# A change to a kernel

A Trainium2 kernel in raw Bass. Each change is traced through the code before it is run; then its result is given, and at the end why.

## The inputs

From the reference program:

~~~python
D_MODEL = 1024
BATCH = 1
SEQ = 256
DEPTH = 2
RET_WIDTH = D_MODEL // 2
RET_HEAD_DIM = 64
RET_HEADS = RET_WIDTH // RET_HEAD_DIM
DIFF_WIDTH = D_MODEL - RET_WIDTH
DIFF_HEAD_DIM = 64
DIFF_V_DIM = 2 * DIFF_HEAD_DIM
DIFF_HEADS = DIFF_WIDTH // DIFF_V_DIM
MIX_WIDTH = RET_WIDTH + DIFF_WIDTH
D_IN_PROJ = 4 * RET_WIDTH + 3 * DIFF_WIDTH
D_FF = -(-8 * D_MODEL // (3 * 256)) * 256
CHUNK = 128
Q_BLOCK = 128
EPS = 1e-6
MIX_WIDTH_2 = D_MODEL
GROUP_WIDTH = MIX_WIDTH_2 // 4
MIX_HEAD_DIM = 64
MIX_HEADS = MIX_WIDTH_2 // MIX_HEAD_DIM
SC_WIDTH = GROUP_WIDTH
SC_KERNEL = 3
MLA_HEADS = 4
MLA_NOPE = 64
MLA_ROPE = 32
MLA_V = GROUP_WIDTH // MLA_HEADS
MLA_Q_RANK = 256
MLA_KV_RANK = 128
ROPE_THETA = 10000.0
CF_WIDTH = GROUP_WIDTH
CF_KERNEL = 31
SWA_Q_HEADS = 4
SWA_KV_HEADS = 2
SWA_HEAD_DIM = GROUP_WIDTH // SWA_Q_HEADS
WINDOW = 128
PEER_HEADS = 8
PEER_NKEYS = 128
PEER_EXPERTS = PEER_NKEYS * PEER_NKEYS
PEER_QDIM = 256
PEER_HALF = PEER_QDIM // 2
PEER_TOPK = 16
def setup_inputs(seed=0):
    out = dict(first_inputs(seed))
    for name, value in second_inputs(seed + 1).items():
        if name != "x":
            out[name + "_2"] = value
    return out
def setup_inputs(seed=0):
    import zlib
    import numpy as np
    out = dict(_drawn_inputs(seed))
    spreads = {}
    factors = {'ret_norm_g': 3.207,
     'dq_norm_g': 3.043,
     'dk_norm_g': 2.896,
     'diff_norm_g': 2.78,
     'mla_q_norm_2': 8.0,
     'mla_kv_norm_2': 7.001,
     'cf_dw_b_2': 4.803,
     'cf_ln_g_2': 7.205,
     'cf_ln_b_2': 6.94,
     'swa_sinks_2': 8.0,
     'mix_norm_g_2': 4.957}
    for name, (base, spread) in spreads.items():
        noise = np.random.default_rng([zlib.crc32(name.encode()), seed]).standard_normal(out[name].shape)
        drawn = base * np.exp(spread * noise) if base else spread * noise
        out[name] = __import__('jax').numpy.asarray(drawn.astype(out[name].dtype))
    for name, factor in factors.items():
        out[name] = (out[name] * factor).astype(out[name].dtype)
    return out
~~~

## The kernel

This version passes the check below. Parts that the changes do not touch are left out, as marked.

~~~python
from contextlib import ExitStack
import numpy as np
import concourse.bass as bass
from concourse import mybir
F32 = mybir.dt.float32
F32R = mybir.dt.float32r
BF16 = mybir.dt.bfloat16
U32 = mybir.dt.uint32
I32 = mybir.dt.int32
ALU = mybir.AluOpType
ACT = mybir.ActivationFunctionType
AX_X = mybir.AxisListType.X
P = 128
DEPTH = 2
SEQ = 256
D = 1024
TT = SEQ // P
DT = D // P
# ... lines 19 to 23 left out
ALPHA = (2 * DEPTH) ** 0.25
# ... lines 25 to 29 left out
AH = 4
# ... lines 31 to 49 left out
PAIR_ROW = 2 * D
# ... lines 51 to 70 left out
NTH_RAW = [RAW_HOME[:c].count(RAW_HOME[c]) for c in range(N2)]
RAW_BEFORE = [max((k for k in range(c) if RAW_HOME[k] == RAW_HOME[c]), default=None) for c in range(N2)]
PARK_FREE = N2_MIX + 6
FIRST_LAP = (0, 1, 2, 3, 4, 5, 7, 8, 9, 0, 1, 2, 3, 4, 5, 6)
LAP = (7, 8, 9, 0, 1, 2, 3, 4, 5, 6)
FIRST_PICKS = (0, 1, TOP // 2)
# ... lines 77 to 82 stand in the diff
SMALL2 = dict(uq=2 * AH * QK, ukv=512)
def low_parts(c):
    return c + 1 - len([k for k in DVE_LOW if k <= c])
def spans(fields):
    out, at = {}, 0
    for k, n in fields.items():
# ... lines 89 to 91 left out
class Banks:
    def __init__(self, plan):
        self.index, self.slot, self.held, self.nth, self.chunks = {}, {}, {}, {}, {}
        count, chunks, latest = {}, 0, {}
        for at, (name, who, n) in enumerate(plan):
# ... lines 97 to 99 left out
            if isinstance(who, str):
                count[who] = count.get(who, 0) + 1
                self.index[name] = len(self.index)
                self.nth[name] = (who, count[who])
            else:
                self.nth[name] = who
# ... lines 106 to 146 left out
def two_blocks_kernel(nc, x_in, pos_in, stream, col1, row1, col2, row2, small2, sub2, inv_in, table, out):
    r1, NR1 = spans(ROW1)
    r2, NR2 = spans(ROW2)
    c2, NC2 = spans(COL2)
    m2, NM2 = spans(SMALL2)
    with ExitStack() as ctx:
        def sb(name, shape, dt=F32):
# ... lines 154 to 160 stand in the diff
        ident = sb("ident", [P, P])
        iota_k = sb("iota_k", [P, NK])
        distances = sb("distances", [P, 3, 3 * P])
        rel, after, before = distances[:, 0], distances[:, 1], distances[:, 2]
        absd = sb("absd", [P, 3 * P])
        causal = sb("causal", [P, 3 * P])
# ... lines 167 to 172 stand in the diff
        invf, pos_f, pos_i = trig[:, 0:16], trig[:, 16:18], trig[:, 18:20].bitcast(I32)
        angle = trig[:, 20:52].rearrange("p (t f) -> p t f", t=TT)
        turns = trig[:, 52:116].rearrange("p (b t f) -> p b t f", b=2, t=TT)
        turn_n = trig[:, 116:180].rearrange("p (b t f) -> p b t f", b=2, t=TT)
        eps1 = sb("eps1", [P, 1])
# ... lines 178 to 187 left out
        with ExitStack() as until_rows:
            def split_sb(name, shape):
                return until_rows.enter_context(nc.sbuf_tensor(name, shape, F32R))
# ... lines 191 to 215 left out
        xn = carve(TT, D)
# ... lines 217 to 260 left out
        mix2 = carve(TT, D)
# ... lines 262 to 350 left out
        ypre = rs[:, 0].rearrange("p h k n -> p (h k n)").rearrange("p (t d) -> p t d", t=TT)
        bn3 = st3[:, 0:24].rearrange("p (t c s) -> p t c s", t=TT, c=2)
        mv3 = st3[:, 24:28].rearrange("p (t s) -> p t s", t=TT)
        std3, rstd3 = st3[:, 28:30], st3[:, 30:32]
        ps = ctx.enter_context(nc.psum_tensor("ps", [P, 8, 512], F32))
        FF_BANK = 6
        acc = [ps[:, i, :] for i in range(4)]
        def probs(k):
            return acc[2 + k // 2 % 2].rearrange("p (t c) -> p t c", t=TT) if k % 2 else prob[:, k % 4]
# ... lines 360 to 365 left out
        mask_ready = sem("mask_ready")
# ... lines 367 to 370 left out
        out_done = sem("out_done")
# ... lines 372 to 428 left out
        tile_ready = sem("tile_ready")
# ... lines 430 to 432 left out
        def bank(banks, name):
            return ps[:, 4 + banks.slot[name], :]
# ... lines 435 to 438 left out
        def take_bank(eng, banks, name):
            eng.wait_ge(bank_full, banks.index[name] + 1)
            return bank(banks, name)
        def after_emptied(eng, banks, name):
            who, n = banks.nth[name]
# ... lines 444 to 450 left out
            def settle(self):
                self.eng.wait_ge(self.s, self.n)
# ... lines 453 to 458 left out
        def low_part_made(eng, c):
            if c in DVE_LOW:
                eng.wait_ge(dve_lo_ready, DVE_LOW.index(c) + 1)
# ... lines 462 to 465 left out
        def _(sp):
            def load(c, slot):
                sp.dma_start(raws_at[slot], stream[c]).then_inc(w_ready[slot], 16)
            def load_layer1(base, n, slots, params):
                for dst, src in params:
                    sp.dma_start(dst, src).then_inc(par_ready, 16)
                head = slots + n % slots
                for c in range(EARLY, head):
                    if c >= slots:
                        sp.wait_ge(lo_ready, c - slots + 1)
                    load(base + c, c % slots)
                with sp.Fori(0, (n - head) // slots) as i:
                    for k in range(slots):
                        sp.wait_ge(lo_ready, i * slots + (head + k - slots + 1))
# ... lines 480 to 483 left out
            def load_layer2(base, params, late):
                for c in range(EARLY, N2):
                    if RAW_BEFORE[c] is not None:
                        low_part_made(sp, RAW_BEFORE[c])
                    if RAW_HOME[c] == RAW2:
                        sp.wait_ge(w_used, PARK_FREE)
                    if c == RAW2 - 1:
                        sp.wait_ge(mask_ready, MASKS)
                    load(base + c, RAW_HOME[c])
                    if c == PARAMS_AT:
                        for dst, src in params:
                            sp.dma_start(dst, src).then_inc(par_ready, 16)
                    if c == LATE_AT:
                        for dst, src in late:
                            sp.dma_start(dst, src).then_inc(late_ready, 16)
            def turn(n, chunks, low, following, rows=0):
                sp.wait_ge(hi_ready, chunks)
                sp.wait_ge(lo_ready, low)
                if rows and following is not None:
                    sp.wait_ge(dots_ready, rows)
                sp.sem_inc(first, 1)
                sp.wait_ge(first, 1)
                sp.sem_clear(range(w_ready[0].num, w_ready[-1].num + 1))
                if following is not None:
                    load_early(following)
                for s in arrived.values():
                    sp.wait_ge(s, n)
                sp.sem_inc(first, 1)
                sp.wait_ge(first, 2)
                sp.sem_clear(range(first.num, last.num + 1))
                sp.sem_inc(opened, 1)
            with nc.allow_non_contiguous_dma(reason="256 positions"):
                sp.dma_start(pos_i, pos_in.rearrange("(t p) -> p t", p=P)).then_inc(setup_in, 16)
            sp.dma_start(invf, inv_in.partition_broadcast(P)).then_inc(setup_in, 16)
            sp.dma_start(x_res[:], x_in.rearrange("(t p) d -> p t d", p=P)).then_inc(x_loaded, 16)
            load_early(0)
            sp.wait_ge(x_loaded, 16)
            sp.sem_inc(opened, 1)
# ... lines 522 to 541 stand in the diff
        def _(pe):
            class Stream:
                def __init__(self, slots, narrow, made):
                    self.slots, self.narrow, self.made, self.c, self.owed, self.fresh = slots, narrow, made, 0, 0, None
                def rows(self, d):
                    if self.fresh is not None and d % 2 == 0:
# ... lines 548 to 556 left out
                def mm(self, o, lhsT, rhs, start, stop, signal=None):
                    ins = nc.tensor.matmul(o, lhsT, rhs, start=start, stop=stop)
                    if signal is not None:
                        ins.then_inc(signal, 1)
                    elif self.owed:
                        ins.then_inc(w_used, self.owed)
                        self.owed = 0
                    return ins
                def mm3(self, o, a, b, start, stop, signal=None):
                    self.mm(o, a[0], b[0], start, False)
                    self.mm(o, a[0], b[1], False, False)
                    return self.mm(o, a[1], b[0], False, stop, signal)
# ... lines 569 to 571 left out
            ALL = slice(None)
            def transpose_rows(w, banks, name, src, rows, also=None):
                bs = [open_bank(pe, banks, f"{name}{i}") for i in range(4)]
                for t in range(TT):
# ... lines 576 to 579 left out
                    for i in range(4):
                        for k in range(2):
                            f = 2 * i + k
                            ins = nc.tensor.transpose(bs[i][:, k * SEQ + t * P:k * SEQ + (t + 1) * P],
                                                      src[:, t, f * P:(f + 1) * P], ident[:])
# ... lines 585 to 597 left out
            def token_group(w, outs, signal, halfway=None):
                for c in range(DT // 2):
# ... lines 600 to 603 left out
                    for t in range(TT):
                        for k in range(2):
                            d = 2 * c + k
                            end = d == DT - 1
                            w.mm3(outs[t], part(hT, ALL, d, slice(t * P, (t + 1) * P)), part(ww, ALL, k), d == 0, end,
                                  signal if end else None)
                    w.owed += 1
            def hidden_blocks(w, n, ups, unroll, at_bank):
# ... lines 612 to 617 left out
                def way_in(at, i, parity, owed):
                    o = ps[:, at_bank + parity, :]
# ... lines 620 to 627 left out
                def way_out(at, i, parity, u, owed, start, stop):
# ... lines 629 to 631 left out
                    for t in range(TT):
                        for c in range(2):
                            end = t == TT - 1 and c == 1
                            w.mm3(acc[2 * t + c], (hidw_hi[:, parity, t * P:(t + 1) * P], hidw_lo[:, parity, t * P:(t + 1) * P]),
                                  part(ww, ALL, slice(c * 512, (c + 1) * 512)), start, stop,
# ... lines 637 to 652 left out
            def block1():
# ... lines 654 to 656 left out
                for k in range(2):
                    token_group(w, [acc[2 * k + t] for t in range(TT)], dqk_full)
# ... lines 659 to 664 left out
                def turned(h):
                    b = open_bank(pe, B, f"dT{h}")
                    for k in range(2):
                        for t in range(TT):
                            ins = nc.tensor.transpose(b[:, k * SEQ + t * P:k * SEQ + (t + 1) * P],
                                                      dqk[:, t, k, h * P:(h + 1) * P], ident[:])
                    ins.then_inc(bank_full, 1)
                def diff_scores(k):
# ... lines 673 to 675 left out
                    r = slice(64 * m, 64 * m + 64)
                    for t in range(TT):
                        w.mm(b[:, t * SEQ:(t + 1) * SEQ], dqkT[r, h, 0, t * P:(t + 1) * P], dqkT[r, h, 1, :],
# ... lines 679 to 693 left out
                def ret_scores(p):
                    for h in (2 * p, 2 * p + 1):
                        b = open_bank(pe, B, f"S{h}")
                        r = slice(64 * (h % 2), 64 * (h % 2) + 64)
                        for s in range(TT):
                            w.mm(b[:, s * SEQ:(s + 1) * SEQ], rqkT[r, 4 + p, s * P:(s + 1) * P], rqkT[r, p, :],
                                 True, True, bank_full if s else None)
                def ret_out(p):
                    for h in (2 * p, 2 * p + 1):
                        after_emptied(pe, B, f"S{h}")
                        for t in range(TT):
                            for s in range(TT):
                                end = h == RH - 1 and t == TT - 1 and s == TT - 1
                                w.mm(acc[t][:, h * 64:(h + 1) * 64], scored(h)[:, s, t * P:(t + 1) * P],
# ... lines 708 to 718 left out
                def attn_turned(h):
                    b = open_bank(pe, B, f"aT{h}")
                    pe.wait_ge(attn_ready, TT * (h + 1))
                    for s in range(TT):
                        for t in range(TT):
                            ins = nc.tensor.transpose(b[:, s * SEQ + t * P:s * SEQ + (t + 1) * P],
                                                      attn(h, t)[:, s * P:(s + 1) * P], ident[:])
                    ins.then_inc(bank_full, 1)
                def diff_out(h):
                    after_emptied(pe, B, f"aT{h}")
                    for t in range(TT):
                        for s in range(TT):
                            end = h == DH - 1 and t == TT - 1 and s == TT - 1
                            w.mm(sums[t][:, h * P:(h + 1) * P], attnT[:, h % 2, s, t * P:(t + 1) * P],
# ... lines 733 to 741 left out
                def mix_turned(half, ready, n):
                    at = (2 * half, 2 * half + 1)
                    bs = [open_bank(pe, B, f"mT{i}") for i in at]
                    for t in range(TT):
                        pe.wait_ge(ready, n + t + 1)
                        for i, b in zip(at, bs):
                            for k in range(2):
                                f = 2 * i + k
                                ins = nc.tensor.transpose(b[:, k * SEQ + t * P:k * SEQ + (t + 1) * P],
                                                          mix[:, t, f * P:(f + 1) * P], ident[:])
# ... lines 752 to 756 left out
                def way_out(c, g):
                    ww = [x.rearrange("p (d c) -> p d c", d=2) for x in w.take()]
                    after_emptied(pe, B, f"mT{g}")
                    for t in range(TT):
                        for k in range(2):
                            first_part, last_part = g == 0 and k == 0, g == DT // 2 - 1 and k == 1
                            w.mm3(acc[2 * t + c], part(hT, ALL, 2 * g + k, slice(t * P, (t + 1) * P)), part(ww, ALL, k),
# ... lines 764 to 776 left out
            def block2():
                B = banks2
                w = Stream(PAIR2, N2_NARROW, lambda c: low_part_made(pe, c))
                transpose_rows(w, B, "xT", x_res, None)
# ... lines 781 to 798 left out
                for k in range(2):
                    for t in range(TT):
                        ins = nc.tensor.transpose(b[:, k * SEQ + t * P:k * SEQ + (t + 1) * P],
                                                  mtok[:, t, k * P:(k + 1) * P], ident[:])
                ins.then_inc(bank_full, 1)
                b = open_bank(pe, B, "ckvT")
                for t in range(TT):
                    ins = nc.tensor.transpose(b[:, t * P:(t + 1) * P], mtok[:, t, 2 * P:3 * P], ident[:])
# ... lines 807 to 809 left out
                for t in range(TT):
                    ins = nc.tensor.transpose(b[:, t * 32:(t + 1) * 32], krf[:, t * P:(t + 1) * P], ident[0:32, 0:32])
                ins.then_inc(bank_full, 1)
                project("scc")
                def scores(name, keys):
                    b = open_bank(pe, B, name)
                    for t in range(TT):
                        lhsT, rhs = keys(t)
                        n = (t + 1) * P
                        w.mm(b[:, t * SEQ:t * SEQ + n], lhsT, rhs[:, 0:n], True, True, bank_full if t else None)
                after_emptied(pe, B, "swk")
                for h in range(AH):
                    r = slice(64 * (h // 2), 64 * (h // 2) + 64)
                    scores(f"ws{h}", lambda t: (swqk[r, h % 2, t * P:(t + 1) * P], swqk[r, 2, :]))
                pe.wait_ge(late_ready, 32)
                uq = small_sb[:, slice(*m2["uq"])].rearrange("p (k c) -> p k c", k=2)
                after_emptied(pe, B, "cqT")
                for t in range(TT):
                    b = open_bank(pe, B, f"uq{t}")
                    for k in range(2):
                        w.mm(b[:, 0:AH * QK], cqT[:, k, t * P:(t + 1) * P], uq[:, k, :], k == 0, k == 1,
                             bank_full if k else None)
                after_emptied(pe, B, "ckvT")
                for t in range(TT):
                    b = open_bank(pe, B, f"kv{t}")
                    w.mm(b, ckvT[:, t * P:(t + 1) * P], small_sb[:, slice(*m2["ukv"])], True, True, bank_full)
                project("sch")
                def attend(k0, name, values, sums, between):
                    def outs(h):
                        after_emptied(pe, B, f"{name}{h}")
                        for t in range(TT):
                            for s in range(t + 1):
                                end = h == AH - 1 and t == TT - 1 and s == t
                                w.mm(sums[:, t * SEQ + h * 64:t * SEQ + (h + 1) * 64], probT[:, h % 2, t + s, :],
                                     values(s, h), s == 0, s == t, out_full if end else None)
                    for h in range(AH):
                        b = open_bank(pe, B, f"{name}{h}")
                        pe.wait_ge(exp_ready, k0 + h + 1)
                        for t in range(TT):
                            for s in range(t + 1):
                                ins = nc.tensor.transpose(b[:, (t + s) * P:(t + s + 1) * P],
                                                          prob2[:, (k0 + h) % 4, t, s * P:(s + 1) * P], ident[:])
# ... lines 852 to 857 left out
                def group_means():
                    b = open_bank(pe, B, "scn")
                    pe.wait_ge(sc_squared, 1)
                    for t in range(TT):
                        for k in range(2):
                            at = 2 * (2 * t + k)
                            w.mm(b[:, at:at + 2], sc_sq[:, k, t * P:(t + 1) * P], group_mean[:, 0:P:64], True, True,
                                 bank_full if t and k else None)
                def group_scales():
                    b = open_bank(pe, B, "scr")
                    pe.wait_ge(sc_rooted, 1)
                    for k in range(2):
                        for t in range(TT):
                            x = sc_std[:, t, k * P:(k + 1) * P]
                            ins = nc.tensor.transpose(b[:, k * SEQ + t * P:k * SEQ + (t + 1) * P], x, ident[:])
                    ins.then_inc(bank_full, 1)
                def mix_transposes(name, g, n):
                    b = open_bank(pe, B, name)
                    pe.wait_ge(mixnorm_ready, n)
                    for t in range(TT):
                        for k in range(2):
                            ins = nc.tensor.transpose(b[:, k * SEQ + t * P:k * SEQ + (t + 1) * P],
                                                      mix2[:, t, (2 * g + k) * P:(2 * g + k + 1) * P], ident[:])
# ... lines 881 to 884 left out
                def mix_out(c, g):
                    ww = [x.rearrange("p (d c) -> p d c", d=2) for x in w.take()]
                    for t in range(TT):
                        for k in range(2):
                            first_part, last_part = g == SC and k == 0, g == MLA and k == 1
                            w.mm3(acc[2 * t + c], part(hT, ALL, 2 * g + k, slice(t * P, (t + 1) * P)), part(ww, ALL, k),
# ... lines 891 to 893 left out
                attend(0, "wT", lambda s, h: mtok[:, s, 384 + 64 * (h // 2):448 + 64 * (h // 2)], acc[1], {2: group_means})
                group_scales()
                pe.wait_ge(rope_ready, 1)
                for h in range(AH):
                    b = open_bank(pe, B, f"kT{h}")
                    for k, src in ((0, qtok), (1, kcat)):
                        for t in range(TT):
                            ins = nc.tensor.transpose(b[0:QK, k * SEQ + t * P:k * SEQ + (t + 1) * P],
                                                      src[:, t, h, :], ident[:])
# ... lines 903 to 910 left out
                for t in range(TT):
                    for k in range(2):
                        ins = nc.tensor.transpose(b[:, t * SEQ + k * P:t * SEQ + (k + 1) * P],
                                                  cv[:, k, t * P:(t + 1) * P], ident[:])
                ins.then_inc(bank_full, 1)
                attend(AH, "pT", lambda s, h: vtok[:, s, h, :], acc[3], {2: lambda: mix_transposes("mTw", SW, 1)})
# ... lines 917 to 923 left out
                def mix_out_by_tile(parts):
                    taken = []
                    for t in range(TT):
                        for j, (c, g) in enumerate(parts):
# ... lines 928 to 930 left out
                            for k in range(2):
                                last_part = g == MLA and k == 1
                                w.mm3(acc[2 * t + c], part(hT, ALL, 2 * g + k, slice(t * P, (t + 1) * P)),
# ... lines 934 to 937 left out
                def rows_turned(t, i):
                    b = open_bank(pe, B, f"hT{2 * t + i}")
                    pe.wait_ge(rows_ready, t + 1)
                    for k in range(4):
                        f = 4 * i + k
                        ins = nc.tensor.transpose(b[:, k * P:(k + 1) * P], x_res[:, t, f * P:(f + 1) * P], ident[:])
# ... lines 944 to 948 left out
                def query_part(o, t, k, some):
                    if len(first_query) == k:
                        first_query.append([x.rearrange("p (d c) -> p d c", d=DT) for x in w.take()])
                    for d in some:
# ... lines 953 to 955 left out
                        w.mm3(o, part(first_query[k], ALL, d), part(hT, ALL, d, slice(t * P, (t + 1) * P)), d == 0, end,
                              bank_full if end and (k or t == 0) else None)
                def tile_scores(o, t, k, signal):
                    w.mm(o, pqT[:, 0, k, t * P:(t + 1) * P], sub_sb[:, k, :], True, True, signal)
# ... lines 960 to 968 left out
                def key_scores(h):
                    b = open_bank(pe, B, f"rs{h}")
                    after_emptied(pe, B, f"q{h}")
                    for t in range(TT):
                        for k in range(2):
                            at = (2 * t + k) * NK
                            w.mm(b[:, at:at + NK], pqT[:, h % 2, k, t * P:(t + 1) * P], sub_sb[:, 2 * h + k, :],
                                 True, True, bank_full if t and k else None)
                def weighted_rows(b):
                    for n in BATCH_ROWS[b]:
                        t, first_row, last_row = n // TILE_ROWS, n % TILE_ROWS == 0, n % TILE_ROWS == TILE_ROWS - 1
                        pe.wait_ge(diag_ready, n + 1)
                        for c in range(2):
                            very_last = n == ROWS - 1 and c == 0
                            signal = row_used if very_last else None if c == 0 else out_full if last_row else row_used
                            w.mm(acc[2 * t + c], diag[:, n % DIAGS, :], slots[slot_of[n]][:, D + c * 512:D + (c + 1) * 512],
# ... lines 985 to 1004 left out
                key_scores(1)
                weighted_rows(1)
                weighted_rows(2)
                query(2, 0)
                weighted_rows(3)
# ... lines 1010 to 1017 stand in the diff
                        if b == UNIT_BATCHES * h - 15:
                            query(h, 1)
                        if b == UNIT_BATCHES * h - 14:
                            key_scores(h)
                assert w.owed == 0
# ... lines 1023 to 1029 left out
        def _(pool):
            pool.memset(ident[:], 0.0).then_inc(const_ready, 1)
# ... lines 1032 to 1034 left out
            pool.affine_select(out=ident[:], in_=ident[:], compare_op=ALU.not_equal, fill=1.0, base=0,
# ... lines 1036 to 1038 left out
            def second_constants():
                pool.iota(iota_k[:], pattern=[[1, NK]], base=0, channel_multiplier=0,
                          allow_small_or_imprecise_dtypes=True).then_inc(mask_ready, 1)
                pool.memset(causal[:], 0.0).then_inc(mask_ready, 1)
                pool.wait_ge(rel_ready, 1)
                for h in range(AH):
                    pool.tensor_scalar(window[:, h], rel, 2.0 ** (-2.0 * (h + 1)) * 64 ** 0.5, 0.0, ALU.mult,
                                       ALU.add).then_inc(mask_ready, 1)
                pool.wait_ge(mask_ready, 2 + AH)
                pool.affine_select(out=causal[:], in_=causal[:], compare_op=ALU.is_ge, fill=NEG, base=P,
                                   pattern=[[-1, 3 * P]], channel_multiplier=1).then_inc(mask_ready, 1)
                for h in range(AH):
                    pool.affine_select(out=window[:, h], in_=window[:, h], compare_op=ALU.is_ge, fill=NEG, base=P,
                                       pattern=[[-1, 3 * P]], channel_multiplier=1).then_inc(mask_ready, 1)
                pool.wait_ge(mask_ready, 3 + 2 * AH)
                for h in range(AH):
                    pool.affine_select(out=window[:, h], in_=window[:, h], compare_op=ALU.is_gt, fill=NEG, base=0,
                                       pattern=[[1, 3 * P]], channel_multiplier=-1).then_inc(mask_ready, 1)
                for a in range(2):
                    for b in range(2):
                        pool.wait_ge(mask_ready, 3 + 3 * AH + 2 * a + b)
# ... lines 1060 to 1065 stand in the diff
                    pool.wait_ge(w_used, c - at + used_before(at, pairs, narrow))
                pair = pair_of(at, pairs, narrow)
                pool.tensor_tensor(w_lo[pair], raws_at[RAW_HOME[at] if narrow == N2_NARROW else at % raws], w_hi[pair].bitcast(F32),
                                   ALU.subtract).then_inc(lo_ready, 1)
            def split_layer(n, raws, pairs, pause, between):
                turn = max(raws, pairs)
# ... lines 1072 to 1082 left out
            def gains_of_gate():
# ... lines 1084 to 1086 left out
                g = row1_sb[:, slice(*r1["ret_g"])].unsqueeze(1).broadcast_to([P, RH, 64])
# ... lines 1088 to 1090 left out
            def rotate():
# ... lines 1092 to 1104 left out
                step(T(kcat[:, :, :, 80:96], k[2], k[3], ALU.add))
# ... lines 1106 to 1110 left out
                step(T(q2, q_turn[:, 2], q_turn[:, 3], ALU.add))
# ... lines 1112 to 1117 left out
            def fetch_rows():
# ... lines 1119 to 1121 left out
                for n in range(ROWS):
# ... lines 1123 to 1125 left out
                    if u == 0 and at in FIRST_PICKS:
                        pool.wait_ge(picks_ready, FIRST_PICKS.index(at) + 1)
                    elif at == 0:
                        pool.wait_ge(picks_ready, u + len(FIRST_PICKS))
                    if n == FIRST_LAP.index(7):
                        pool.wait_ge(w_used, N2_NARROW - 2)
                    if n == FIRST_LAP.index(6):
# ... lines 1133 to 1154 left out
        def _(act):
# ... lines 1156 to 1160 left out
            class Split:
                def __init__(self, raws, pairs, head, narrow):
                    self.raws, self.pairs, self.head, self.narrow, self.c = raws, pairs, head, narrow, 0
                def one(self, c, i=0, step=0):
                    in_block2 = self.narrow == N2_NARROW
                    slot = RAW_HOME[c] if in_block2 else c % self.raws
                    nth = NTH_RAW[c] if in_block2 else c // self.raws
                    act.wait_ge(w_ready[slot], i * (16 * step // self.raws) + 16 * (nth + 1))
# ... lines 1169 to 1189 left out
            def mix_high(B, w, half):
                for i in (2 * half, 2 * half + 1):
# ... lines 1192 to 1196 left out
            def hidden(w, base, n, ups, unroll, func, at_bank):
                per = ups + 1
                def one(i, u, free, ahead):
# ... lines 1200 to 1204 left out
                    A(hid[:, u % 2, :], ps[:, at_bank + u % 2, 0:SEQ], func).then_inc(hid_ready, 1)
# ... lines 1206 to 1213 left out
            def block1():
# ... lines 1215 to 1217 left out
                A(xn[:, 0, :], x_res[:, 0, :], ACT.Square, accum_out=ss_x[:, 0:1]).then_inc(act_step, 1)
                act.wait_ge(act_step, 1)
                root(None, std_x[:, 0:1], ss_x[:, 0:1], 1.0 / D, eps1)
                root(1, std_x[:, 1:2], ss_x[:, 1:2], 1.0 / D, eps1)
# ... lines 1222 to 1224 left out
                A(dece, row1_sb[:, slice(*r1["dec"])], ACT.Exp).then_inc(dec_ready, 1)
# ... lines 1226 to 1228 left out
                def group_squares(k):
                    act.wait_ge(dqk_full, TT * (k + 1))
                    for t in range(TT):
                        A(sq[:, TT * k + t, :], acc[2 * k + t], ACT.Square).then_inc(squared, 1)
# ... lines 1233 to 1281 left out
                for t in range(TT):
                    A(ret_sq[:, t, :], acc[t], ACT.Square).then_inc(squared, 1)
# ... lines 1284 to 1290 left out
                for t in range(TT):
                    for h in range(DH):
                        c = slice(h * P, (h + 1) * P)
# ... lines 1294 to 1301 left out
                A(std_x[:, 0:1], ss_x[:, 0:1], ACT.Sqrt, bias=eps_x[:, 0:1], scale=1.0 / D).then_inc(std_ready, 1)
                act.wait_ge(ms_ready, 5)
                A(xn[:, 1, 512:D], x_res[:, 1, 512:D], ACT.Square, accum_out=ss_x[:, 1:2]).then_inc(act_step, 1)
                act.wait_ge(act_step, 3)
                A(std_x[:, 1:2], ss_x[:, 1:2], ACT.Sqrt, bias=eps_x[:, 1:2], scale=1.0 / D).then_inc(std_ready, 1)
                empty_transposed(B, w, "fT", col1_sb[:, DT:2 * DT])
                hidden(w, base, FF_BLOCKS, 2, 2, ACT.Silu, FF_BANK)
            def block2():
                B = banks2
                w = Split(RAW2, PAIR2, N2_QUERY + AHEAD, N2_NARROW)
                sinks = row2_sb[:, slice(*r2["sinks"])]
# ... lines 1313 to 1329 left out
                col = lambda k: col2_sb[:, slice(*c2[k])]
# ... lines 1331 to 1445 left out
                def diags_of(b):
# ... lines 1447 to 1455 left out
                    for n in BATCH_ROWS[b]:
# ... lines 1457 to 1459 left out
                        A(diag[:, n % DIAGS, :], ident[:], ACT.Copy, scale=acts[:, n:n + 1]).then_inc(diag_ready, 1)
# ... lines 1461 to 1506 left out
        def _(dve):
# ... lines 1508 to 1518 left out
            def angles():
# ... lines 1520 to 1538 left out
                both = angle.unsqueeze(1).broadcast_to([P, 2, TT, 16])
# ... lines 1540 to 1596 left out
            def normed_rows(step, t, n):
# ... lines 1598 to 1600 left out
                V.tensor_scalar(xn[:, t, :], x_res[:, t, :], rstd_x[:, t:t + 1], None, ALU.mult).then_inc(rows_ready, 1)
            def block1(l):
# ... lines 1603 to 1605 left out
                par = lambda k: row1_sb[:, slice(*r1[k])]
# ... lines 1607 to 1759 left out
            def block2(l):
# ... lines 1761 to 1763 left out
                par = lambda k: row2_sb[:, slice(*r2[k])]
# ... lines 1765 to 1776 left out
                dve.wait_ge(mask_ready, MASKS)
                dve.wait_ge(par_ready, 32)
                step(V.tensor_scalar(nsink, par("sinks"), -1.0, None, ALU.mult))
                def conv(dst, src, taps, w, bias, some):
                    for k in some:
                        for c in range(2):
# ... lines 1783 to 1786 left out
                            else:
                                dve.wait_ge(dve_step, step.n - 1)
                                step(V.scalar_tensor_tensor(out=dst[:, c, :], in0=x, scalar=tap, in1=dst[:, c, :],
                                                            op0=ALU.mult, op1=ALU.add))
                def long_conv(a, z):
                    conv(cv, cfu, CF_K, col("cf_w"), col("cf_bias"), range(a, z))
                def biased(k):
# ... lines 1794 to 1796 left out
                    if k >= 4:
                        dve.wait_ge(bank_full, B.index[f"wT{h}"] + 1)
                    for t in range(TT):
                        n, at = (t + 1) * P, P - t * P
                        mask = window[:, h, at:at + n] if sinks else causal[:, at:at + n]
                        ins = V.tensor_tensor_reduce(out=prob2[:, k % 4, t, 0:n], in0=b[:, t * SEQ:t * SEQ + n], in1=mask,
                                                     scale=(64 if sinks else QK) ** -0.5, scalar=REPLACED,
                                                     op0=ALU.add, op1=ALU.max, accum_out=rowmax2[:, k, t:t + 1])
# ... lines 1805 to 1811 left out
                def mean_squares(g):
# ... lines 1813 to 1816 left out
                    for t in range(TT):
                        step(V.tensor_reduce(ss_x2[:, t, 4 * g:4 * g + 4], grouped(sq3[:, t, :], 4), AX_X, ALU.add))
# ... lines 1819 to 1835 left out
                def rows_low(t, i):
# ... lines 1837 to 1839 left out
                    f, at = slice(4 * i, 4 * i + 4), slice(t * P, (t + 1) * P)
                    V.tensor_tensor(hT_lo[:, f, at], b, hT_hi[:, f, at].bitcast(F32), ALU.subtract).then_inc(emptied["dve"], 1)
                def norm_sums(step, t, between=None):
                    for c in range(2):
                        if c and between is not None:
                            between()
                        half = slice(c * 512, (c + 1) * 512)
                        dve.wait_ge(out_full, 3 + 2 * t + c)
                        step(V.scalar_tensor_tensor(out=hpre[:, t, half], in0=x_res[:, t, half], scalar=ALPHA,
                                                    in1=acc[2 * t + c], op0=ALU.mult, op1=ALU.add))
                        step.settle()
                        step(V.bn_stats(bn[:, t, c, :], hpre[:, t, half]))
# ... lines 1852 to 1855 left out
                def norm_rows(step, t):
                    step(V.scalar_tensor_tensor(out=hpre[:, t, :], in0=hpre[:, t, :], scalar=mv[:, t, 0:1],
                                                in1=par("ln1_g"), op0=ALU.subtract, op1=ALU.mult))
# ... lines 1859 to 1861 left out
                    V.scalar_tensor_tensor(out=x_res[:, t, :], in0=hpre[:, t, :], scalar=rstd_l[:, t:t + 1],
                                           in1=par("ln1_b"), op0=ALU.mult, op1=ALU.add).then_inc(rows_ready, 1)
# ... lines 1864 to 1902 left out
                step(V.tensor_tensor(sums2[:, 0:AH, :], sums2[:, 0:AH, :], esink, ALU.add))
# ... lines 1904 to 1927 left out
                attended(acc[1], 0, SW)
# ... lines 1929 to 1936 left out
                for t in range(TT):
                    step(V.bn_stats(bn[:, t, 0, :], cvt[:, t, :]))
# ... lines 1939 to 1952 left out
                step(V.tensor_tensor(cvt, cvt, under(par("cf_g"), TT), ALU.mult))
                step.settle()
                step(V.tensor_tensor(cvt, cvt, under(par("cf_b"), TT), ALU.add))
# ... lines 1956 to 1961 left out
                attended(acc[3], AH, MLA)
# ... lines 1963 to 1995 left out
                def candidates():
                    step(V.tensor_tensor(grouped(cand, TOP), over(topv[:, 0, :], TOP), under(topv[:, 1, :], TOP), ALU.add))
# ... lines 1998 to 2011 left out
                def top_pick():
# ... lines 2013 to 2015 left out
                    step(V.scalar_tensor_tensor(out=keys[:, 0, 0:1], in0=topf[:, 0, 0:1], scalar=float(NK), in1=topf[:, 1, 0:1],
                                                op0=ALU.mult, op1=ALU.add))
                    step.settle()
                    V.tensor_scalar(picked[:, 0, 0:1], keys[:, 0, 0:1], par("table_at"), None, ALU.add).then_inc(picks_ready, 1)
# ... lines 2020 to 2043 left out
                ALL_PICKS, EARLY_PICKS, LATER_PICKS = slice(0, TOP), slice(1, TOP // 2), slice(TOP // 2, TOP)
# ... lines 2045 to 2052 left out
                def rows_of(u, some):
                    step(V.tensor_reduce(keys[:, :, some], eq[:, :, some, :], AX_X, ALU.add))
                    step.settle()
                    step(V.scalar_tensor_tensor(out=keys[:, 0, some], in0=keys[:, 0, some], scalar=float(NK), in1=keys[:, 1, some],
                                                op0=ALU.mult, op1=ALU.add))
                    step.settle()
                    V.tensor_scalar(picked[:, u, some], keys[:, 0, some], par("table_at"), None, ALU.add).then_inc(picks_ready, 1)
# ... lines 2060 to 2069 left out
                def dots_of(b):
                    for n in BATCH_ROWS[b]:
                        slot = slot_of[n]
                        dve.wait_ge(row_landed[slot], l * (16 * slot_uses[slot]) + 16 * (nth_use[n] + 1))
                        x = slots[slot][:, 0:D]
                        ins = V.tensor_tensor_reduce(out=x, in0=x, in1=x_res[:, n // TILE_ROWS, :], scale=1.0, scalar=0.0,
                                                     op0=ALU.mult, op1=ALU.add, accum_out=dots[:, n:n + 1])
                    ins.then_inc(dots_ready, 1)
                half = lambda c: slice(c * 512, (c + 1) * 512)
                def sums_and_means(t):
                    for c in range(2):
                        if t == TT - 1 and c == 0:
# ... lines 2082 to 2103 stand in the diff
                top_pick()
                rows_low(1, 0)
                rows_low(1, 1)
                list_rest(1)
                candidates()
                best_first(0)
# ... lines 2110 to 2123 left out
                            stage(v)
                    if (u, at) == (PH, UNIT_BATCHES - 1):
                        sums_and_means(0)
                    if (u, at) == (PH + 1, UNIT_BATCHES - 1):
                        normed(0)
# ... lines 2129 to 2135 stand in the diff
            angles()
            for n, layer in ((1, block1), (1 + DEPTH, block2)):
                with dve.Fori(0, DEPTH) as l:
                    enter_layer(dve, "dve", l + n)
                    n_steps = layer(l)
# ... lines 2141 to 2163 left out
def _stream2(w_in, w_out, w_q):
    at = dict(scb=0, scc=256, sch=512, cq=768, cfa=1184, cfg=1440, swq=1696, swk=1952, swv=2080)
    q = w_in[:, at["swq"]:at["swk"]].reshape(D, AH, 64)[:, [0, 2, 1, 3]].reshape(D, 256)
# ... lines 2167 to 2180 left out
def kernel(**inputs):
# ... lines 2182 to 2218 left out
    out = nc.dram_tensor("out_x", (SEQ, D), F32, kind="ExternalOutput").ap()
    two_blocks_kernel(nc, *args, out)
    r = run_bass_kernel_spmd(nc, [arrays], core_ids=[0])
    return r.results[0]["out_x"].reshape(1, SEQ, D)
~~~

## The check

Each version is built for the chip and then run in the instruction-level simulator with its race detector on. The run must end, and the outputs must be finite and agree with the reference within bounds. A version can fail by a data race, a semaphore race, a deadlock, NaN or inf, wrong values, a read of memory that it has not written, or a refusal by the build. The simulator fills memory that was never written with NaN and refuses most reads of bytes that still belong to an earlier tile. The race detector takes semaphore waits and drains, with what follows from them, as order. Queue order serves between TensorE's matmuls and transposes, except in the row-tile case below; on another engine it does not order a compute instruction's write after an earlier compute instruction's read, whatever the distance. It also counts as data races, when nothing orders them, two engines on one PSUM bank and 32-partition quadrant, reads included; two matmuls from different row tiles of one tiling mode into one bank and quadrant; and two Pool instructions in which different Q7 cores both read or both write the same 16 partitions, the cores being counted from each operand's start partition. A wait on an engine's compute instruction covers its earlier compute instructions. Most reads of SBUF or PSUM bytes last written under another tensor's name are refused, padding included.

## Change 1, to the kernel above

~~~diff
--- before.py
+++ after.py
@@ -77,6 +77,7 @@
 SELECT_AT = {0: 0, 1: 0, 2: 3, 3: 3}
 SELECT_AT.update({b: 1 for u in range(2, UNITS) for b in range(u * UNIT_BATCHES - 12 + 2 * (u == 2), u * UNIT_BATCHES - 6 + 2 * (u == 2))})
 ALL_SLOTS_FROM = 100
+OWN_ROWS_AT = (50, 100)
 ROW1 = dict(ret_g=64, dq_g=64, dk_g=64, diff_g=128, lq=128, lk=128, dec=16, lam_init=1, out_scale=1)
 ROW2 = dict(ln1_g=D, ln1_b=D, ln2_g=D, ln2_b=D, cf_g=256, cf_b=256, sinks=AH, table_at=1)
 COL2 = dict(sc_w=2 * SC_K, cf_w=2 * CF_K, cf_bias=2, mq_g=2, mkv_g=1, mix_g=DT)
@@ -154,7 +155,7 @@
             return ctx.enter_context(nc.sbuf_tensor(name, shape, dt))
         def sem(name):
             return ctx.enter_context(nc.semaphore(name))
-        MASKS = 3 + 3 * AH + 4
+        MASKS = 3 + 3 * AH + 4 + 1
         x_res = sb("x_res", [P, TT, D])
         raw = sb("raw", [P, RAW2 - 1, CH])
         RING = max(PAIR1, PAIR2)
@@ -167,6 +168,7 @@
         window = sb("window", [P, AH, 3 * P])
         alibi = window
         group_mean = absd[:, 0:P]
+        alpha_ident = absd[:, P:2 * P]
         cos_t = sb("cos_t", [P, TT, 16])
         sin_t = sb("sin_t", [P, TT, 16])
         trig = sb("trig", [P, 180])
@@ -522,20 +524,21 @@
             with sp.Fori(0, DEPTH) as l:
                 load_layer1(l * N1, N1, RAW1, ((col1_sb[:], col1[l]), (row1_sb, row1[l].partition_broadcast(P))))
                 turn(l + 1, N1, N1, l * N1 + N1)
-            def store_tile(t):
-                sp.wait_ge(tile_ready, t + 1)
-                sp.dma_start(out[t * P:(t + 1) * P], x_res[:, t, :]).then_inc(out_done, 16)
+            def store(t, c, nth):
+                sp.wait_ge(tile_ready, nth)
+                sp.dma_start(out[t * P:(t + 1) * P, c], x_res[:, t, c]).then_inc(out_done, 16)
             def layer2(l, following):
                 load_layer2(l * N2 + DEPTH * N1, ((col2_sb[:], col2[l]), (row2_sb[:], row2[l].partition_broadcast(P))),
                             ((small_sb, small2[l]), (sub_sb, sub2[l])))
                 if following is None:
-                    for t in range(TT):
-                        store_tile(t)
+                    store(0, slice(0, D), 1)
+                    store(1, slice(0, 512), 2)
+                    store(1, slice(512, D), 3)
                 turn(l + (1 + DEPTH), N2, low_parts(N2 - 1), following, BATCHES)
             with sp.Fori(0, DEPTH - 1) as l:
                 layer2(l, l * N2 + (DEPTH * N1 + N2))
             layer2(DEPTH - 1, None)
-            sp.wait_ge(out_done, 16 * TT)
+            sp.wait_ge(out_done, 16 * 3)
         CONSTS = 4
         LAST_SUMS = 2 + 2 * TT + TT
         @block.tensor
@@ -1010,8 +1013,13 @@
                 query(2, 1)
                 weighted_rows(4)
                 key_scores(2)
+                def own_rows(t):
+                    for c in range(2):
+                        w.mm(acc[2 * t + c], alpha_ident, x_res[:, t, c * 512:(c + 1) * 512], False, False)
                 for b in range(OPENING + 2, BATCHES):
                     weighted_rows(b)
+                    if b in OWN_ROWS_AT:
+                        own_rows(OWN_ROWS_AT.index(b))
                     for h in range(HEADS_FIRST, PH):
                         if b == UNIT_BATCHES * h - 17:
                             query(h, 0)
@@ -1060,6 +1068,8 @@
                         pool.memset(group_mean[64 * a:64 * a + 64, 64 * b:64 * b + 64],
                                     1.0 / 64 if a == b else 0.0).then_inc(mask_ready, 1)
                 pool.wait_ge(mask_ready, 3 + 3 * AH + 4)
+                pool.tensor_scalar(alpha_ident, ident[:], ALPHA, 0.0, ALU.mult, ALU.add).then_inc(mask_ready, 1)
+                pool.wait_ge(mask_ready, MASKS)
             def low_part(c, at, raws, pairs, narrow):
                 pool.wait_ge(hi_ready, c + 1)
                 if at >= pairs and used_before(at, pairs, narrow) > 0:
@@ -2082,22 +2092,21 @@
                             dve.wait_ge(row_used, rows_done(ROWS - 1))
                         else:
                             dve.wait_ge(out_full, LAST_SUMS - TT + t + 1)
-                        step(V.scalar_tensor_tensor(out=ypre[:, t, half(c)], in0=x_res[:, t, half(c)], scalar=ALPHA,
-                                                    in1=acc[2 * t + c], op0=ALU.mult, op1=ALU.add))
-                        step.settle()
-                        step(V.bn_stats(bn3[:, t, c, :], ypre[:, t, half(c)]))
+                        step(V.bn_stats(bn3[:, t, c, :], acc[2 * t + c]))
                     step.settle()
                     step(V.bn_aggr(mv3[:, t, :], bn3[:, t].rearrange("p c s -> p (c s)")))
                     step.settle()
                     dve.sem_inc(ms_ready, 1)
-                    step(V.scalar_tensor_tensor(out=ypre[:, t, :], in0=ypre[:, t, :], scalar=mv3[:, t, 0:1], in1=par("ln2_g"),
+                    both = ps[:, 2 * t:2 * t + 2, :].rearrange("p c n -> p (c n)")
+                    step(V.scalar_tensor_tensor(out=ypre[:, t, :], in0=both, scalar=mv3[:, t, 0:1], in1=par("ln2_g"),
                                                 op0=ALU.subtract, op1=ALU.mult))
                 def normed(t):
                     dve.wait_ge(std_ready, 8 + t)
                     step(V.reciprocal(rstd3[:, t:t + 1], std3[:, t:t + 1]))
                     step.settle()
-                    V.scalar_tensor_tensor(out=x_res[:, t, :], in0=ypre[:, t, :], scalar=rstd3[:, t:t + 1],
-                                           in1=par("ln2_b"), op0=ALU.mult, op1=ALU.add).then_inc(tile_ready, 1)
+                    for c in (slice(0, D),) if t == 0 else (half(0), half(1)):
+                        V.scalar_tensor_tensor(out=x_res[:, t, c], in0=ypre[:, t, c], scalar=rstd3[:, t:t + 1],
+                                               in1=par("ln2_b")[:, c], op0=ALU.mult, op1=ALU.add).then_inc(tile_ready, 1)
                 list_first(0)
                 list_rest(0)
                 list_first(1)
@@ -2129,7 +2138,7 @@
                 assert not picking
                 sums_and_means(1)
                 normed(1)
-                dve.wait_ge(tile_ready, TT)
+                dve.wait_ge(tile_ready, 1 + 2)
                 return step.n
             dve.wait_ge(const_ready, CONSTS)
             setup()
~~~

### Trace

1. The diff, in order.
   - `OWN_ROWS_AT = (50, 100)`: two batch indices, used by TensorE.
   - `MASKS` goes from 19 to 20: `mask_ready`, waited on by SP and DVE.
   - `alpha_ident = absd[:, P:2 * P]`: columns 128..255 of the F32 tensor `absd`.
   - SP stores: `store(t, c, nth)`, three DMAs, `tile_ready` 1, 2, 3, `out_done` 48.
   - TensorE: `own_rows(t)` adds two matmuls per tile into `acc[2t]` and `acc[2t+1]` (PSUM banks 0..3).
   - Pool: one `tensor_scalar` into `alpha_ident`, then a wait for `MASKS`.
   - DVE: the ALPHA multiply-add into `ypre` goes. `bn_stats` and the centring step read PSUM. `normed(1)` writes two halves. The final wait is 3.

2. Count of `mask_ready`. The iota and the causal memset give 2, and the window products give 6, matching `wait_ge(mask_ready, 2 + AH)`. The causal select gives 7, the first window selects 11 (`3 + 2 * AH`), and the second ones 15. The four `group_mean` memsets wait for 15, 16, 17 and 18 and end at 19. The new instruction waits for 19 and increments to 20, which equals the new `MASKS`. The SP wait at `c == RAW2 - 1` and the wait at the top of DVE's `block2` both use the name, so both ask for 20. Nothing Pool waits for between 19 and 20 depends on either of them. No deadlock arises.

3. The Pool instruction. `pool.tensor_scalar(alpha_ident, ident[:], ALPHA, 0.0, ALU.mult, ALU.add)` has SBUF input and output, and the same form as the window products. Both operands start at partition 0. Could it clash with the memset starting at partition 64, whose cores are counted from there? The Trainium skill's GPSIMD page says consecutive Pool instructions do not order the Q7 cores. Here `pool.wait_ge(mask_ready, 3 + 3 * AH + 4)` stands between them, and `wait_ge(mask_ready, MASKS)` stands after the new write. Closed.

4. Are columns 128..255 of `absd` free at that time? `group_mean` overwrites columns 0..127 of the same tensor at the same place, and `window`, which is also `alibi`, is overwritten earlier still. The readers of `absd` and the call site of `second_constants` are left out. The printed aliases are `group_mean = absd[:, 0:P]` and this one, which are disjoint. The raw buffer that waits for `MASKS` has an omitted home; two 512-column parts make a chunk 1024 wide, which the 384 columns of `absd` cannot hold. Apart from `own_rows`, no printed line touches columns 128..255 after the write.

5. Does TensorE see `alpha_ident` written? DVE waits for `MASKS` before any block 2 work, and TensorE waits on results that follow from that, such as `rows_ready` in `rows_turned`. All 128 x 128 values are written under the name `absd`. The matrix is diagonal, so `lhsT.T @ rhs` gives ALPHA times `x_res`.

6. Does TensorE see `x_res[:, t]` complete? `norm_rows` ends with an increment of `rows_ready`, and `rows_turned(t, i)` waits for `t + 1` before its transposes. These precede the batch loop. Both operands are F32 and the moving operand is 512 columns, one bank. Closed.

7. Which tile is open at batches 50 and 100? The definitions of `BATCHES` and `UNIT_BATCHES` are left out. `query(h, 0)` runs at `UNIT_BATCHES * h - 17`, inside a loop that starts after batch 4. With the first looped head being 3, since `query(2, ...)` is written out, 8 batches per unit give 7, 9 and 10, directly after the opening. Sixteen units then give about 128 batches, with tile 0 in 0..63 and tile 1 from 64 on. `sums_and_means(0)` comes at unit 8, batch 7, about batch 71. So 50 lies inside tile 0's group and 100 inside tile 1's.

8. The accumulation flags. Under that geometry a tile's first weighted row has already opened the group in both banks, and `own_rows` uses `False, False`. The PSUM page of the Trainium skill says a matmul without `first_mm` adds where the bit is set, and that region was fully written. The closing row comes later. At batch 50 banks 0 and 1 receive the addition, at 100 banks 2 and 3. Named banks sit at `4 + slot`, so their start flags cannot clear these bits.

9. Signals of the added matmuls. They go through `w.mm` with `signal=None`, so a pending `owed` may attach to one of them. Matmuls complete in program order by the TensorE page, so such an increment still follows the uses it reports. The `row_used` and `out_full` counts are unchanged.

10. DVE against TensorE on PSUM. For t = 0 both `bn_stats` follow the wait for `out_full >= 8 - 2 + 0 + 1 = 7`. TensorE is then on banks 2 and 3, while DVE reads banks 0 and 1, in the centring step also. At t = 1, c = 0 waits for `row_used` from the last matmul into bank 2, and TensorE writes bank 3 meanwhile; only bank 2 is read. c = 1 waits for `out_full >= 8`. `both` over banks 2 and 3 follows those waits. No two engines share a bank.

11. Legality of the new operands. `bn_stats` takes 512 F32 values from one bank. `both` is `[P, 1024]` contiguous over two banks; the advanced-details page says one instruction may read several PSUM banks. `par("ln2_g")` and the scalar are in SBUF, so there is one PSUM tensor input. The output `ypre` is in SBUF.

12. Was anything lost with the removed `settle`? It ordered the `ypre` write before `bn_stats`, and that write is gone. The two `bn_stats` write disjoint slices and `step.settle()` precedes `bn_aggr`. Another settle precedes `ms_ready` and the centring step. The settle in `normed` after the reciprocal covers the `ypre` write before `ypre` is read.

13. The reads of PSUM now last beyond `ms_ready`. Could something reuse banks 0..3 on that signal? ACT only takes the root from `mv3`. Tile 1 uses banks 2 and 3, and the next layer opens after DVE arrives. DVE first waits for `tile_ready` 3, and those instructions follow the centring step. Closed.

14. Write over `x_res` after the reads. `normed(0)` writes tile 0 after `out_full` 7, which covers the TensorE reads of batch 50. `own_rows(1)` reads only tile 1. `normed(1)` follows `out_full` 8, covering batch 100. DVE's own reads in `dots_of` precede settled steps of the same engine, so a wait covers them too.

15. The tile counts. `normed(0)` gives 1 and `normed(1)` gives 2, then 3. The stores wait for 1, 2 and 3, and send exactly the columns finished by then. DVE waits for 3 in every layer, as before for all its increments. Three DMAs give 48 on `out_done`, and only the full 48 is awaited. The conditional in the `for` parses, and `par("ln2_b")[:, c]` matches each width.

16. Values. Previously `ypre = ALPHA * x_res + acc`; now the bank holds that sum before statistics and centring. F32 products with one nonzero term per column change only rounding. The own-row term enters once per tile, as the two indices are distinct.

17. Weighing. No fault follows from printed lines. The riskiest access is the `own_rows` addition inside an open group. It closes through `False, False` and the later last-row signal, given 8 batches per unit. The residual doubts are that geometry and omitted uses of `absd`. The forecast is that the version passes.

Verdict before the run: it passes the check (chance of passing: 86 in 100).

### Result

The version passed the check. It also gave the right result on a Trainium2 chip.

## Why change 1 passed

A near version failed with a data race:

~~~text
RaceCondition: Serialization hazard (Pool instruction with Q7 core 0 writing SBUF partitions 64-79 then Pool instruction with Q7 core 4 writing SBUF partitions 64-79): the earlier instruction is Pool instruction #237 and engine Pool is only synchronized with Pool instructions through #236 when the current instruction issues; two Q7 cores both reading, or both writing, the same 16 SBUF partitions at the same time can corrupt data and hang the Pool engine (seen on trn2 hardware). Make the Pool engine wait for the earlier instruction's completion before it issues the current one.
Earlier instruction:
[cut]
~~~

From that version to this one:

~~~diff
--- before.py
+++ after.py
@@ -1068,4 +1068,5 @@
                         pool.memset(group_mean[64 * a:64 * a + 64, 64 * b:64 * b + 64],
                                     1.0 / 64 if a == b else 0.0).then_inc(mask_ready, 1)
+                pool.wait_ge(mask_ready, 3 + 3 * AH + 4)
                 pool.tensor_scalar(alpha_ident, ident[:], ALPHA, 0.0, ALU.mult, ALU.add).then_inc(mask_ready, 1)
                 pool.wait_ge(mask_ready, MASKS)
~~~

The weak place is the new Pool write of `alpha_ident`, directly after the four `group_mean` memsets. Those with `a = 1` start at partition 64, so core 0 writes partitions 64-79. The new `tensor_scalar` starts at partition 0, so core 4 writes the same 16. The columns are disjoint (0..127 and 128..255 of `absd`), but the rule concerns the cores and partitions, not bytes. The message and the check state this rule.

`pool.wait_ge(mask_ready, 3 + 3 * AH + 4)` keeps them apart. The count is 15 before the memsets and 19 after them, and the wait asks for 19. The near version lacks exactly that line. There the last wait before the new instruction is the loop's `3 + 3 * AH + 2 * a + b`, which is 18 at `a = b = 1` and covers the memsets only through the third.

This fits the message: Pool is synchronized through #236, while #237 is outstanding. Likely #236 is the third memset, #237 the fourth, and the current instruction the `tensor_scalar`; the message prints only #237 as the earlier one.

On the PSUM side, `own_rows` adds with `False, False`. DVE reads banks 0 and 1 after `out_full` 7. It reads bank 2 after `row_used` and bank 3 after `out_full` 8. The simulator and the chip run both gave the right result.

The trace in hindsight. The forecast was right. Step 3 decided it: it asked whether the new Pool write could clash with the memset starting at partition 64, and closed it with the wait that the near version lacks. Step 5's "before any block 2 work" goes beyond the printed code: lines of DVE's `block2` before its wait for `MASKS` are left out. The `rows_ready` increments in `norm_rows`, which it needs, do come after that wait. Recounted: 2, 6, 7, 11, 15, 19, 20 on `mask_ready`; 7 and 8 on `out_full`; 3 on `tile_ready`; 48 on `out_done`. Step 4 rested on left-out lines for the chunk width and the readers of `absd`. Step 7 inferred 8 batches per unit and about 128 batches. The passing run settles, for this build, the doubts about other uses of `absd` and about batches 50 and 100 lying inside their tiles' groups; the exact geometry stays unprinted.

To carry over. When a Pool instruction is added after Pool writes that start at another partition, map both operands to Q7 cores from their start partitions, and check that a wait covers the last earlier instruction, even where the columns are disjoint.
